# A change to a kernel

A Trainium2 kernel in raw Bass. Each change is traced through the code before it is run; then its result is given, and at the end why.

## The inputs

From the reference program:

~~~python
D_MODEL = 1024
BATCH = 1
SEQ = 256
DEPTH = 2
EPS = 1e-6
NEG_INF = -1e30
FORCE_SCORE = 1e9
HEAD_DIM = 64
ATT_SCALE = HEAD_DIM ** -0.5
NSA_HEADS = 8
NSA_KV_GROUPS = 2
NSA_HPG = NSA_HEADS // NSA_KV_GROUPS
CMP_LEN = 32
CMP_STRIDE = 16
CMP_HIDDEN = 2 * HEAD_DIM
SEL_LEN = 64
SEL_TOPN = 16
WINDOW = 512
NSA_QBLOCK = 64
SB_HEADS = 8
SB_QBLOCK = 128
NSA_Q_W = NSA_HEADS * HEAD_DIM
NSA_KV_W = NSA_KV_GROUPS * HEAD_DIM
NSA_GATE_W = 3 * NSA_HEADS
SB_W = SB_HEADS * HEAD_DIM
ATT_SPLIT_W = [NSA_Q_W] + [NSA_KV_W] * 6 + [NSA_GATE_W] + [SB_W] * 3
ATT_IN_W = sum(ATT_SPLIT_W)
ATT_OUT_W = NSA_Q_W + SB_W
HGRN_EXPAND = 128
HGRN_HEADS = D_MODEL // HGRN_EXPAND
HGRN_DK = HGRN_EXPAND
HGRN_W = HGRN_HEADS * HGRN_DK
HGRN_DV = D_MODEL // HGRN_HEADS
HGRN_CHUNK = 64
REC_IN_W = 2 * HGRN_W + 2 * HGRN_HEADS * HGRN_DV
MOE_GROUPS = 4
MOE_EPG = 8
MOE_EXPERTS = MOE_GROUPS * MOE_EPG
MOE_TOPK = 2
MOE_FF = 256
N_ATT = (DEPTH + 1) // 2
N_REC = DEPTH // 2
~~~

The reference program's inputs, by name, type and shape:

~~~text
x: float32 [1, 256, 1024]
norm_mix: float32 [2, 1024]
norm_ffn: float32 [2, 1024]
att_w_in: float32 [1, 1024, 2840]
att_w_out: float32 [1, 1024, 1024]
cmp_pe_k: float32 [1, 32, 64]
cmp_w1_k: float32 [1, 2048, 128]
cmp_w2_k: float32 [1, 128, 64]
cmp_pe_v: float32 [1, 32, 64]
cmp_w1_v: float32 [1, 2048, 128]
cmp_w2_v: float32 [1, 128, 64]
rec_w_in: float32 [1, 1024, 4096]
rec_lb_logits: float32 [2, 1024]
rec_gnorm: float32 [1, 128]
rec_w_out: float32 [1, 1024, 1024]
moe_w_grp: float32 [2, 1024, 4]
moe_b_grp: float32 [2, 4]
moe_w_exp: float32 [2, 1024, 32]
moe_b_exp: float32 [2, 32]
moe_w_gate: float32 [2, 32, 1024, 256]
moe_w_up: float32 [2, 32, 1024, 256]
moe_w_down: float32 [2, 32, 256, 1024]
final_norm: float32 [1024]
~~~

## The kernel

This version passes the check below. Parts that the changes do not touch are left out, as marked.

~~~python
from contextlib import ExitStack
import concourse.bass as bass
from concourse import mybir
F32 = mybir.dt.float32
F32R = mybir.dt.float32r
I32 = mybir.dt.int32
ALU = mybir.AluOpType
ACT = mybir.ActivationFunctionType
AX = mybir.AxisListType
P = 128
T = 256
TT = T // P
D = 1024
KD = D // P
NL = 2
# ... lines 16 to 28 left out
NE = GR * EPG
FF = 256
KF = FF // P
QE = 4
CAP = P // QE
NQ = NE // QE
PASS_MAX = T // CAP
# ... lines 36 to 38 left out
assert SPARE == QE == KD // 2
# ... lines 40 to 52 left out
def ring_plan():
    needed, loads = [], []
    last_use, count = [-1] * NU, [0] * NU
    for u, pick in enumerate(RING_SLOT):
# ... lines 57 to 60 left out
    for l, end in ((0, ATT_UNITS), (1, ATT_UNITS + REC_UNITS)):
        for slot, need in zip(FIRST_SLOTS[l] + DOWN_SLOTS[l][:1], FIRST_NEEDED[l] + (DOWN_NEEDED[l],)):
            assert need == max(u for u in range(end) if RING_SLOT[u] == slot) + 1
# ... lines 64 to 72 left out
CMP_PRODUCT = {"pe": 1, "hidden": 2, "turned": 3, "kv": 4, "scores": 5, "pT": 6, "pv": 8}
CMP_STEP = {"pe": 1, "rows": 3, "inner": 4, "h": 7, "shifted": 8, "p": 10}
READY = {"ident": 1, "eps": 2, "kv2_zero": 3, "later": 4, "rec": 5, "rec_zero": 7}
class Chain:
    def __init__(self, eng, semaphore, base=0):
        self.eng, self.semaphore, self.base, self.n = eng, semaphore, base, 0
# ... lines 79 to 104 left out
def hybrid_trunk(nc, x, norm_mix, norm_ffn, att_w_in, att_w_out, cmp_pe_k, cmp_w1_k, cmp_w2_k, cmp_pe_v,
                 cmp_w1_v, cmp_w2_v, rec_w_in, rec_lb_logits, rec_gnorm, rec_w_out, moe_w_grp, moe_b_grp,
                 moe_w_exp, moe_b_exp, moe_w_gate, moe_w_up, moe_w_down, final_norm, out):
    ctx = ExitStack()
    with ctx:
# ... lines 110 to 145 left out
        passes_f = sb("passes_f", [P, PASS_MAX])
        passes = [sb(f"passes{l}", [1, 1], I32) for l in range(NL)]
# ... lines 148 to 225 left out
        def rounded(name, shape, place, at=0):
            return nc.alloc_sbuf_tensor_at(name, shape, F32R, offset=address[place] + at)
# ... lines 228 to 260 left out
        slots = a(TT, QE, CAP)
        logit_rows = slots.rearrange("p t e c -> p (t e c)")
        slots_share = a(TT, QE, CAP)
# ... lines 264 to 267 left out
        hidT = a(KF, P)
# ... lines 269 to 271 left out
        gatheredT = xT[:, 0:4, :].rearrange("p k t -> p (k t)").rearrange("p (k c) -> p k c", k=KD)
        y_rows = xT[:, 4:8, :].rearrange("p k t -> p (k t)")
        block = ctx.enter_context(nc.Block())
        def arrival(u):
            return s[f"unit{RING_SLOT[u]}_loaded"], 32 * RING_LOADS[u]
        def load(sp, dst, parts, arrived):
            for i, (part, src) in enumerate(parts):
                sp.dma_start(part(dst), src).then_inc(arrived if i < 2 else s["cmp_w1_rest"], 16)
        def load_ring(sp, u, parts):
            if RING_NEEDED[u] and not BASE_REC <= u < BASE_REC + FIRST_REC:
                sp.wait_ge(s["unit_used"], RING_NEEDED[u])
            load(sp, ring[:, RING_SLOT[u], :], parts, arrival(u)[0])
        def gate_up_slots(l, parity):
            return [spare[:, e, :] if parity else ring[:, FIRST_SLOTS[l][e], :] for e in range(QE)]
        def down_slots(l, last=False):
            return [ring[:, i, :] for i in (FIRST_SLOTS[l][2:] if last else DOWN_SLOTS[l])]
        def cols(w, c0, n):
            v = w.rearrange("(p k) n -> p k n", k=KD)[:, :, c0:c0 + n]
            half = KD // 2
            return [(lambda r, i=i: r[:, 0:KD * n].rearrange("p (k n) -> p k n", k=KD)[:, i * half:(i + 1) * half, :],
                     v[:, i * half:(i + 1) * half, :]) for i in range(2)]
        def out_cols(w, c0):
            v = w.rearrange("(j p) n -> p j n", p=P)[:, :, c0:c0 + 512]
            return [(lambda r, i=i: r.rearrange("p (j n) -> p j n", n=512)[:, 4 * i:4 * i + 4, :],
                     v[:, 4 * i:4 * i + 4, :]) for i in range(2)]
        def first_units(l):
            wg = moe_w_gate[l].rearrange("(q e) (p c r) f -> q c p e (r f)", e=QE, p=P, c=KD // 2)
            wu = moe_w_up[l].rearrange("(q e) (p c r) f -> q c p e (r f)", e=QE, p=P, c=KD // 2)
            for c in range(KD // 2):
                yield [(lambda r, i=i: r.rearrange("p (w e f) -> p w e f", w=2, e=QE)[:, i], w[0][c])
                       for i, w in enumerate((wg, wu))]
        def load_gate_up(sp, l, q, parity, e):
            half = KD * FF
            for i, w in enumerate((moe_w_gate, moe_w_up)):
# ... lines 306 to 317 stand in the diff
                sp.dma_start(h[:, t, :], x[0, t * P:(t + 1) * P, :]).then_inc(s[f"x_loaded{t}"], 16)
            att, w_out = att_w_in[0], att_w_out[0]
            def blocks(width, *pieces):
                parts, at = [], 0
                for c0, n in pieces:
                    parts.append((lambda r, at=at, n=n: r[:, 0:KD * width].rearrange("p (k n) -> p k n", k=KD)
                                  [:, :, at:at + n], att.rearrange("(p k) n -> p k n", k=KD)[:, :, c0:c0 + n]))
                    at += n
                return parts
            plan = [cols(att, 0, 512), blocks(512, (C_KC, 3 * P), (C_KW, P)),
                    blocks(WG, (C_VS, P), (C_VW, WG - P)),
                    [(lambda r, i=i, odd=odd: r.rearrange("p (w j n) -> p w j n", w=2, n=P)[odd * DH:(odd + 1) * DH, i],
                      w[0].rearrange("(j odd d) n -> odd d j n", odd=2, d=DH)[odd])
                     for i, w in enumerate((cmp_w1_k, cmp_w1_v)) for odd in range(2)],
                    cols(att, C_QB, 512), cols(att, C_KB, 512), cols(att, C_VB, 512),
                    out_cols(w_out, 0), out_cols(w_out, 512)]
            assert len(plan) == ATT_UNITS
            for u, parts in enumerate(plan):
                load_ring(sp, u, parts)
            rec, w_out = rec_w_in[0], rec_w_out[0]
            plan_rec = [cols(rec, c, 512) for c in (1024, 1536, 0, 512, 2048, 2560, 3072, 3584)]
            plan_rec += [out_cols(w_out, 0), out_cols(w_out, 512)]
            assert len(plan_rec) == REC_UNITS
            more = 0
            for l in range(NL):
                if l:
                    for i, parts in enumerate(plan_rec):
                        if i < 2:
                            sp.wait_ge(s["gate_up0"], NQ * more + NQ - 1)
                        elif i < FIRST_REC:
                            sp.wait_ge(s["down0"], NQ * more + NQ)
                        load_ring(sp, BASE_REC + i, parts)
                first = list(first_units(l))
                def load_first(c):
                    sp.wait_ge(s["unit_used"], FIRST_NEEDED[l][c])
                    load(sp, gate_up_slots(l, 0)[c], first[c], s[f"first_loaded{c}"])
                for c in range(3):
                    load_first(c)
                free = [(s["nsa_pv"], 8), (s["sb_pv"], SB_H)] if l == 0 else [(s["a_used"], 1), (s["recT_psum"], 4)]
                for e in range(QE):
                    if e % 2 == 0:
                        sp.wait_ge(*free[e // 2])
                    load_gate_up(sp, l, 1, 1, e)
                load_first(3)
                sp.wait_ge(s["unit_used"], DOWN_NEEDED[l])
                load_down(sp, l, 0)
                for e in range(QE):
                    if e < QE - 1:
                        sp.wait_ge(s["first_used"], 3 * l + e + 1)
                    else:
                        sp.wait_ge(s[f"gate_up{l}"], 1)
                    load_gate_up(sp, l, 2, 0, e)
                sp.wait_ge(s[f"down{l}"], 1)
                load_down(sp, l, 1)
                def later_pair(i):
                    for q, parity in ((2 * i + 1, 1), (2 * i + 2, 0)):
                        sp.wait_ge(s[f"gate_up{l}"], q - 1)
                        for e in range(QE):
                            load_gate_up(sp, l, q, parity, e)
                        sp.wait_ge(s[f"down{l}"], q - 1)
                        load_down(sp, l, q - 1)
                with sp.Fori(1, 3) as i:
                    later_pair(i)
                sp.wait_ge(s[f"gate_up{l}"], NQ - 2)
                for e in range(QE):
                    load_gate_up(sp, l, NQ - 1, 1, e)
# ... lines 384 to 390 stand in the diff
                    with sp.Fori(0, more) as r:
                        with sp.Fori(0, NQ // 2) as i:
                            for parity in range(2):
                                q = 2 * i + parity
                                sp.wait_ge(s[f"down{l}"], q + NQ * (r + 1))
                                for e in range(QE):
                                    load_gate_up(sp, l, q, parity, e)
                                load_down(sp, l, q)
            for t in range(TT):
                sp.wait_ge(s["xg_done"], 2 * 2 * NL + t + 1)
                sp.dma_start(out[0, t * P:(t + 1) * P, :], xg[:, t, :]).then_inc(s["out_done"], 16)
            sp.wait_ge(s["out_done"], 16 * TT)
        @block.gpsimd
        def _(pool):
            link = Chain(pool, s["pool_chain"])
            def gain_load(v):
                src = [norm_mix[0], norm_ffn[0], norm_mix[1], norm_ffn[1], final_norm][v]
                if v:
                    pool.wait_ge(s["xg_done"], TT * v)
                pool.dma_start(gain[:, :], src.partition_broadcast(P)).then_inc(s["gain_loaded"], 16)
            def route_load(l):
                if l:
                    pool.wait_ge(s["route_used"], l)
                pool.dma_start(w_route[:, :, 0:GR], moe_w_grp[l].rearrange("(p k) n -> p k n", k=KD))\
                    .then_inc(s["route_loaded"], 16)
                pool.dma_start(w_route[:, :, GR:GR + NE], moe_w_exp[l].rearrange("(p k) n -> p k n", k=KD))\
                    .then_inc(s["route_loaded"], 16)
                pool.dma_start(b_route[0:GR, :], moe_b_grp[l].rearrange("(n one) -> n one", one=1))\
                    .then_inc(s["route_loaded"], 16)
                pool.dma_start(b_route[GR:GR + NE, :], moe_b_exp[l].rearrange("(n one) -> n one", one=1))\
                    .then_inc(s["route_loaded"], 16)
            def clear_rows(l):
                pool.wait_ge(s["mix_psum"], 8 * l + 8)
# ... lines 424 to 515 left out
        START, FIRST, SECOND, ROUTE, NORM = 16, 8, 3, 19, 10
# ... lines 517 to 520 left out
        def _(act):
# ... lines 522 to 572 left out
            for i, pe in enumerate((cmp_pe_k, cmp_pe_v)):
                act.dma_start(pe_rows[0:LP, i, :], pe[0].rearrange("(j two) d -> j (two d)", two=2))\
                    .then_inc(s["cmp_small"], 16)
            for i, w in enumerate((cmp_w2_k, cmp_w2_v)):
# ... lines 577 to 584 left out
            def proj(n):
# ... lines 586 to 590 left out
                elif n == 2:
# ... lines 592 to 600 left out
                elif n == 4:
                    act.activation(vsw[:, 0, :], src[:, 0:280], ACT.Copy).then_inc(s["proj_even"], 1)
                elif n == 6:
                    act.activation(qbT[:, 0:2, :], src.rearrange("p (a t) -> p a t", a=2), ACT.Copy,
                                   scale=DH ** -0.5).then_inc(s["proj_even"], 1)
                elif n == 8:
                    act.activation(kbT[:, 0:2, :], src.rearrange("p (a t) -> p a t", a=2), ACT.Copy)\
                        .then_inc(s["proj_even"], 1)
                elif n == 10:
# ... lines 610 to 663 left out
                    exp_ln(0)
                n = PROJ_AT.get(u)
                if n in (6, 8, 10):
                    proj(n)
                if n in (6, 7, 8, 9):
                    act.wait_ge(s["proj_psum"], n + 1)
                    for r in (2 * n - 8, 2 * n - 7):
                        split_high(U_QB, r)
                if u == 0:
                    act.wait_ge(s["cmp_product"], CMP_PRODUCT["pT"])
                    act.activation(pcT, bank(3).rearrange("p (g t) -> p g t", g=2), ACT.Copy)\
                        .then_inc(s["cmp_pT_done"], 1)
                act.wait_ge(s["nsa_pT"], u + 1)
                if u >= 2:
                    act.wait_ge(s["nsa_pv"], u - 1)
                act.activation(probsT[:, u % 2, 0, :], bank(2), ACT.Copy).then_inc(s["nsa_pT_even"], 1)
            act.wait_ge(s["nsa_pv"], 8)
            for g in range(NSA_G):
                act.activation(mix_hi[:, 2 * g:2 * g + 2, :], bank(6 + g).rearrange("p (a t) -> p a t", a=2),
                               ACT.Copy).then_inc(s["oT_high"], 1)
            exp_ln(1)
            for hd in range(SB_H):
                if hd + 2 < SB_H:
                    exp_ln(hd + 2)
                if hd < 4:
                    split_mix(0, hd)
                act.wait_ge(s["sb_e"], hd + 1)
                if hd >= 3:
                    act.wait_ge(s["sb_pv"], (hd - 3) // 2 * 2 + 2)
                act.activation(za[:, hd % 3, :], bank(SB_BANKS[hd])[:, 0:384], ACT.Exp).then_inc(s["sb_a"], 1)
            def route(l):
                act.wait_ge(s["route_diff"], l + 1)
                for t in range(TT):
                    act.activation(route_t[:, 3, t, 0:GR], logit[:, t, 0:GR], ACT.Exp,
# ... lines 698 to 707 stand in the diff
                act.wait_ge(s[f"egate{l}"], 3 * n + 1)
                act.activation(egate, egate, ACT.Ln, bias=1.0).then_inc(s[f"egate{l}"], 1)
                act.wait_ge(s[f"egate{l}"], 3 * n + 2)
                act.activation(egate, egate, ACT.Exp, scale=-1.0).then_inc(s[f"egate{l}"], 1)
            def turned(l, n):
                act.wait_ge(s[f"hid_psum{l}"], n + 1)
                act.activation(hidT, bank(4)[:, 0:FF].rearrange("p (j c) -> p j c", j=KF), ACT.Copy)\
                    .then_inc(s[f"hidT{l}"], 1)
                act.activation(shareT, bank(4)[:, FF:2 * FF].rearrange("p (t c) -> p t c", t=TT), ACT.Copy)\
                    .then_inc(s[f"shareT{l}"], 1)
            def rows(l, n):
                act.wait_ge(s[f"down{l}"], n + 1)
                act.activation(y_rows[:, 0:512], bank(5), ACT.Copy).then_inc(s[f"y_rows{l}"], 1)
            def body(l, n):
                gathered(l, n)
                turned(l, n - 1)
                silu(l, n)
# ... lines 725 to 748 stand in the diff
            def split_rec(r):
                if r == 0:
                    act.wait_ge(s["down0"], NQ * more + NQ)
                elif r >= 4:
                    act.wait_ge(s["rec_psum"], r - 3 if r < 20 else r // 2 * 2 - 2)
                split_high(BASE_REC, r)
            for t in range(TT):
                norm(2, t, square_moe)
            for t in range(TT):
                split_rec(t)
                xT_half(2, t)
            for r in (2, 3):
                split_rec(r)
            act.wait_ge(s["lb_diff"], 1)
            act.activation(lbt[:, 0:2, :], lbt[:, 0:2, :], ACT.Exp).then_inc(s["lb_exp"], 1)
            def f_exp(m):
                act.activation(rA[:, 2 * m:2 * m + 2, :], bank(4 + m).rearrange("p (a t) -> p a t", a=2), ACT.Exp)\
                    .then_inc(s["rec_f"], 1)
            def log_f(hh):
                sl = slice(4 * hh, 4 * hh + 4)
                act.wait_ge(s["rec_key"], 2 * hh + 2)
                act.activation(rC[:, sl, :], rA[:, sl, :], ACT.Ln, bias=1.0, scale=-1.0)\
                    .then_inc(s["rec_logf"], 1)
            def decay_exps(hh, first):
                sl = slice(4 * hh, 4 * hh + 4)
                if first:
                    act.wait_ge(s["rec_cum"], hh + 1)
                    act.activation(r3[:, sl, :], rB[:, sl, :], ACT.Exp).then_inc(s["rec_exps"], 1)
                    act.wait_ge(s["rec_rel"], hh + 1)
                    act.activation(r1[:, sl, :], rC[:, sl, :], ACT.Exp).then_inc(s["rec_exps"], 1)
                else:
                    act.activation(r2[:, sl, :], rC[:, sl, :], ACT.Exp, scale=-1.0).then_inc(s["rec_exps"], 1)
                    act.wait_ge(s["rec_left"], hh + 1)
# ... lines 782 to 846 left out
        def _(dve):
            link = Chain(dve, s["dve_chain"])
            def norm(v, t):
# ... lines 850 to 854 left out
                rows, dst, g = h[:, t, :], xg[:, t, :], gain[:, :]
                if v < 2 * NL:
                    rows = rows.rearrange("p (j k) -> p j k", k=KD)
                    dst = xg_parts[:, t].rearrange("p k j -> p j k")
                    g = g.rearrange("p (j k) -> p j k", k=KD)
                dve.scalar_tensor_tensor(out=dst, in0=rows, scalar=norm_rstd[:, v, t:t + 1],
# ... lines 861 to 885 left out
            def proj(n):
# ... lines 887 to 892 left out
                elif n == 3:
                    ins = dve.tensor_copy(ksw, pair)
                elif n == 5:
                    ins = dve.tensor_copy(vsw[:, 1, :], src[:, 0:280])
                elif n == 9:
# ... lines 898 to 916 left out
            dve.wait_ge(s["cmp_product"], CMP_PRODUCT["turned"])
# ... lines 918 to 964 left out
            def scale(u):
                t, br, half, nk = u // 4, u // 2 % 2, u % 2, P * (u // 4 + 1)
# ... lines 967 to 969 left out
                gate = gates[:, t, c:c + NSA_H].rearrange("p (g i) -> p g i", g=NSA_G)[:, :, 2 * half:2 * half + 2]
# ... lines 971 to 1076 left out
                dve.tensor_tensor(member[:, :, :], chosen[:, 0], chosen[:, 1], ALU.add)\
                    .then_inc(s["member_done"], 1)
                dve.wait_ge(s["slot_psum"], l + 1)
                dve.wait_ge(s["member_done"], l + 1)
                link(dve.scalar_tensor_tensor(out=slot_of[:, :, :],
                                              in0=bank(6)[:, 0:TT * NE].rearrange("p (t e) -> p t e", t=TT),
                                              scalar=1.0, in1=member[:, :, :], op0=ALU.add, op1=ALU.mult))
            def shares_and_rounds(l):
                dve.wait_ge(s["route_exp"], 3 * (l + 1))
                link(dve.tensor_scalar(route_s[:, 10, :], route_s[:, 5, :], 1.0, None, ALU.add))
                link(dve.tensor_tensor(route_s[:, 11, :], route_s[:, 10, :], route_s[:, 1, :], ALU.mult))
                link(dve.reciprocal(weight[:, 0, :], route_s[:, 11, :]))
                link(dve.tensor_tensor(weight[:, 1, :], weight[:, 0, :], route_s[:, 5, :], ALU.mult))
                link(dve.tensor_tensor(route_t[:, 1], chosen[:, 0], spread(weight[:, 0, :], 2, NE), ALU.mult))
                link(dve.tensor_tensor(share[:, :, :], chosen[:, 1], spread(weight[:, 1, :], 2, NE), ALU.mult))
                link(dve.tensor_tensor(share[:, :, :], share[:, :, :], route_t[:, 1], ALU.add))
                dve.wait_ge(s["total_psum"], l + 1)
                link(dve.tensor_reduce(route_s[:, 8, 0:1], bank(7)[:, 0:NE], AX.X, ALU.max))
                for i in range(PASS_MAX - 1):
                    link(dve.tensor_scalar(passes_f[:, i:i + 1], route_s[:, 8, 0:1], float(CAP * (i + 1)), None,
                                           ALU.is_gt))
                link(dve.tensor_reduce(route_s[:, 9, 0:1], passes_f[:, 0:PASS_MAX - 1], AX.X, ALU.add))
                link(dve.tensor_copy(passes[l][:, :], route_s[0:1, 9, 0:1]))
                dve.sem_inc(s["route_used"], 1)
                dve.sem_inc(s["passes_ready"], 1)
            def expert_columns(table, q):
                return table[:, :, bass.ds(QE * q, QE)].unsqueeze(3).broadcast_to([P, TT, QE, CAP])
            def add_rows(l, m, done):
                dve.wait_ge(s[f"added{l}"], 4 * m + 4)
                for i, b in enumerate(COMBINE_BANKS):
                    t, half = divmod(i, 2)
                    v = h[:, t, half * 512:(half + 1) * 512]
                    dve.wait_ge(s[f"combined{l}"], 4 * m + i + 1)
                    dve.tensor_tensor(v, bank(b), v, ALU.add).then_inc(done, 1)
# ... lines 1111 to 1120 stand in the diff
            def silu(l, n):
                dve.wait_ge(s[f"egate{l}"], 3 * n + 3)
                dve.tensor_tensor(hid_t, bank(3)[:, 0:FF], egate, ALU.mult).then_inc(s[f"hid{l}"], 1)
                dve.wait_ge(s[f"hid{l}"], 2 * n + 1)
                dve.tensor_tensor(hid, bank(3)[:, FF:2 * FF], hid_t, ALU.mult).then_inc(s[f"hid{l}"], 1)
            def rows(l, n):
                dve.wait_ge(s[f"down{l}"], n + 1)
                dve.tensor_copy(y_rows[:, 512:D], bank(6)).then_inc(s[f"y_rows{l}"], 1)
            def body(l, n, last=False):
                gathered(l, n, n)
                add_rows(l, n - 2, s[f"added{l}"])
                silu(l, n)
                if not last:
                    place(l, n + 1)
                rows(l, n - 1)
            def experts(l):
                dve.sem_inc(s[f"added{l}"], 4)
# ... lines 1138 to 1171 stand in the diff
                if l == 0:
                    xT_half(2, 0)
                    split_low(dve, BASE_REC, 0, "rec")
                    xT_half(2, 1)
                    for t in range(TT):
                        x_low(2, t)
                    split_low(dve, BASE_REC, 2, "rec")
            add_mix(0, (0, 1, 4, 5))
            experts(0)
            dve.wait_ge(s["lb_psum"], 1)
            link(dve.tensor_copy(lb, bank(7)[:, 0:2 * RH]))
            link(dve.tensor_tensor(lbt[:, 2, :], lb[:, 0:RH], lb[:, RH:], ALU.max))
            link(dve.tensor_tensor(lbt[:, 0, :], lb[:, 0:RH], lbt[:, 2, :], ALU.subtract))
            dve.tensor_tensor(lbt[:, 1, :], lb[:, RH:], lbt[:, 2, :], ALU.subtract).then_inc(s["lb_diff"], 1)
            dve.wait_ge(s["lb_exp"], 1)
            link(dve.tensor_tensor(lbt[:, 2, :], lbt[:, 0, :], lbt[:, 1, :], ALU.add))
            link(dve.reciprocal(lbt[:, 3, :], lbt[:, 2, :]))
            link(dve.tensor_tensor(lbt[:, 0, :], lbt[:, 0, :], lbt[:, 3, :], ALU.mult))
            def key(m):
                v = rA[:, 2 * m:2 * m + 2, :]
                dve.wait_ge(s["rec_f"], m + 1)
                link(dve.tensor_scalar(v, v, 1.0, None, ALU.add))
                link(dve.reciprocal(v, v))
                dve.tensor_tensor(v, v, spread(lbt[:, 0, 2 * m:2 * m + 2], 2, T), ALU.mult)\
                    .then_inc(s["rec_key"], 1)
            def cumulate(hh):
                sl = slice(4 * hh, 4 * hh + 4)
                flat_cum = rB[:, sl, :].rearrange("p h t -> p (h t)")
                dve.wait_ge(s["rec_logf"], hh + 1)
                dve.tensor_tensor_scan(flat_cum, reset, rC[:, sl, :].rearrange("p h t -> p (h t)"), 0.0,
                                       ALU.mult, ALU.add).then_inc(s["rec_cum"], 1)
                dve.wait_ge(s["rec_cum"], hh + 1)
                cum = flat_cum.rearrange("p (g i) -> p g i", i=CH)
                dve.tensor_tensor(rC[:, sl, :].rearrange("p h (c i) -> p (h c) i", i=CH), cum,
# ... lines 1206 to 1224 left out
            for m in range(16):
# ... lines 1226 to 1229 left out
                elif m < 8:
# ... lines 1231 to 1274 left out
        def _(pe):
# ... lines 1276 to 1278 left out
            def transposes(v, t):
                for half in range(2):
                    pe.wait_ge(s["xg_done"], TT * v + t + 1)
                    for k in range(4):
                        last = pe.transpose(bank(2 * t + half)[:, k * P:(k + 1) * P], xg_parts[:, t, 4 * half + k, :],
                                            ident[:, :])
                    last.then_inc(s["xT_psum"], 1)
            def keep_clock(n, b):
                for _ in range(n):
                    pe.matmul(bank(b)[:, 0:P], ident[:, :], ident[:, :], start=True, stop=True)
            pe.wait_ge(s["const_ready"], READY["ident"])
            keep_clock(START, 7)
            for t in range(TT):
                transposes(0, t)
            keep_clock(FIRST, 7)
# ... lines 1294 to 1305 left out
            def three(dst, ready, a_hi, a_lo, b_hi, b_lo, a_first):
# ... lines 1307 to 1312 left out
                if ready is not None:
# ... lines 1314 to 1320 left out
            def proj(n):
# ... lines 1322 to 1332 left out
                elif n in (4, 5):
# ... lines 1334 to 1337 left out
                elif n in (6, 7, 8, 9):
# ... lines 1339 to 1377 left out
            pe.wait_ge(s["cmp_step"], CMP_STEP["rows"])
# ... lines 1379 to 1399 left out
            def nsa_scores(u):
                t, br, half, nk = u // 4, u // 2 % 2, u % 2, P * (u // 4 + 1)
# ... lines 1402 to 1406 left out
                for j in range(2):
                    for g in range(NSA_G):
                        last = pe.matmul(bank(4 + g)[:, j * nk:(j + 1) * nk], q_of(g * HPG + 2 * half + j, t),
# ... lines 1410 to 1422 left out
            def nsa_pv(u):
                t, br, half = u // 4, u // 2 % 2, u % 2
# ... lines 1425 to 1427 left out
                for kb in range(t + 1):
                    for g in range(NSA_G):
                        acc = bank(6 + g).rearrange("p (a t) -> p a t", a=2)
                        for par in range(2):
                            i = 2 * g + par
                            last = pe.matmul(acc[par * DH:(par + 1) * DH, half, t * P:(t + 1) * P],
# ... lines 1434 to 1437 left out
            def sb_z(pair):
# ... lines 1439 to 1442 left out
                elif pair == 2:
                    pe.wait_ge(s["oT_low"], 2)
                elif pair == 3:
# ... lines 1446 to 1525 left out
            def mix(l, base, banks, tile_ready=None):
# ... lines 1527 to 1540 left out
                for t in range(TT):
                    transposes(2 * l + 1, t)
                    pe.wait_ge(s["xT_front"], TT * (2 * l + 1) + t + 1)
                    pe.wait_ge(s["xT_back"], TT * (2 * l + 1) + t + 1)
                    for k in range(KD):
                        last = pe.matmul(bank(4 + 2 * t)[k % 2 * 64:k % 2 * 64 + GR + NE, 0:P], w_route[:, k, :],
                                         xT[:, k, t * P:(t + 1) * P], start=(k < 2), stop=(k >= KD - 2))
                    last.then_inc(s["route_psum"], 1)
                    if t == 0:
                        keep_clock(SECOND, 7)
            pe.wait_ge(s["oT_high"], 2)
            pe.wait_ge(s["oT_low"], 4)
            pe.wait_ge(s["sb_a"], SB_H)
            mix(0, U_WO, (0, 1, 4, 5))
            def route(l):
                pe.wait_ge(s["route_rows"], 2 * TT * (l + 1))
                pe.wait_ge(s["const_ready"], READY["later"])
                for t in range(TT):
                    last = pe.matmul(logit[:, t, :], logit_rows[:, t * P:(t + 1) * P], both_halves[:, :],
                                     start=True, stop=True)
                last.then_inc(s["route_logit"], 1)
                keep_clock(ROUTE, 3)
                pe.wait_ge(s["member_done"], l + 1)
                both = member[:, :, :].rearrange("p t e -> p (t e)")
                pe.matmul(bank(6)[:, 0:2 * NE], earlier[:, :], both, start=True, stop=True, skip_group_check=True)
                pe.matmul(bank(6)[:, NE:2 * NE], ones[:, :], member[:, 0, :], start=False, stop=True,
                          skip_group_check=True).then_inc(s["slot_psum"], 1)
                pe.matmul(bank(7)[:, 0:NE], ones[:, :], member[:, 0, :], start=True, stop=False)
                pe.matmul(bank(7)[:, 0:NE], ones[:, :], member[:, 1, :], start=False, stop=True)\
                    .then_inc(s["total_psum"], 1)
            def combine(l, m, gathers=None):
                pe.wait_ge(s[f"shareT{l}"], m + 1)
                pe.wait_ge(s[f"y_rows{l}"], 2 * m + 2)
                for i, b in enumerate(COMBINE_BANKS):
                    t, half = divmod(i, 2)
                    if i == 2 and gathers is not None:
# ... lines 1577 to 1585 stand in the diff
                    if k % 4 == 3:
                        last.then_inc(s[f"gathered{l}"], 1)
            def gate_up(l, n, e, k, w):
# ... lines 1589 to 1596 stand in the diff
                        for e in range(QE):
                            last = gate_up(l, 0, e, 2 * c + r, w[:, :, e, r, :])
                    last.then_inc(s["first_used" if c < KD // 2 - 1 else f"gate_up{l}"], 1)
            def later_gate_up(l, n, parity):
                pe.wait_ge(s[f"gatheredT{l}"], 2 * n + 2)
                pe.wait_ge(s[f"gate_up_loaded{l}_{parity}"], 64 * (n + parity))
                w = [v.rearrange("p (w k f) -> p w k f", w=2, k=KD) for v in gate_up_slots(l, parity)]
                for k in range(KD):
                    for e in range(QE):
                        last = gate_up(l, n, e, k, w[e][:, :, k, :])
                last.then_inc(s[f"gate_up{l}"], 1)
            def turn_shares(l, n):
                pe.wait_ge(s[f"slots_share{l}"], n + 1)
                for t in range(TT):
                    pe.transpose(bank(4)[:, FF + t * P:FF + (t + 1) * P],
                                 slots_share[:, t].rearrange("p e c -> p (e c)"), ident[:, :])
            def turn_hidden(l, n):
                pe.wait_ge(s[f"hid{l}"], 2 * n + 2)
                for j in range(KF):
# ... lines 1616 to 1629 stand in the diff
                                             hidT[:, j, e * CAP:(e + 1) * CAP],
                                             w[e // 2][:, e % 2, j, c * 512:(c + 1) * 512],
                                             start=(j == 0), stop=(j == KF - 1))
                last.then_inc(s[f"down{l}"], 1)
            def body(l, n, parity):
                pe.wait_ge(s[f"added{l}"], 4 * n - 4)
                gather(l, n)
                combine(l, n - 2, gathers=n)
                turn_hidden(l, n - 1)
                later_gate_up(l, n, parity)
                down(l, n - 1)
                pe.wait_ge(s[f"shareT{l}"], n)
                turn_shares(l, n)
            def experts(l):
                route(l)
# ... lines 1645 to 1680 stand in the diff
            pe.wait_ge(s["rec_small"], 32)
            pe.transpose(bank(7)[:, 0:2 * RH], lb_rows[0:2 * RH, :], ident[0:2 * RH, 0:2 * RH])\
                .then_inc(s["lb_psum"], 1)
            pe.wait_ge(s["xT_front"], 6)
            pe.wait_ge(s["xT_back"], 6)
            for m in range(8):
                if m == 3:
                    pe.wait_ge(s["lb_diff"], 1)
                b = bank(m + 4 if m < 4 else m - 4)
                for i in range(2):
                    r = 2 * m + i
                    if i:
                        pe.wait_ge(s["w_low_pool"], LOW_POOL["rec"] + m + 1)
                    else:
                        pe.wait_ge(s["w_low_dve"], LOW_DVE["rec"] + m + 1)
                    three(b[:, i * T:(i + 1) * T], (s["x_lo_done"], 2 * TT) if r == 0 else None,
                          lambda k: quarter_hi(r)[:, k, :], lambda k: quarter_lo(BASE_REC, r)[:, k, :],
                          lambda k: x_hi[:, k, :], lambda k: x_lo[:, :, k, :], False).then_inc(s["rec_psum"], 1)
                if m % 2:
                    free_units(1)
            for m in range(8, 16):
                if m == 8:
                    pe.wait_ge(s["rec_f"], 4)
                if m >= 12:
                    pe.wait_ge(s["rec_v"], m - 11)
                pe.wait_ge(s["w_low_dve"], LOW_DVE["rec"] + m + 1)
                pe.wait_ge(s["w_low_pool"], LOW_POOL["rec"] + m + 1)
                high, low = half_parts(BASE_REC, m)
                for t in range(TT):
                    three(bank(4 + m % 4)[:, t * 256:(t + 1) * 256], None,
                          lambda k: x_hi[:, k, t * P:(t + 1) * P], lambda k: x_lo[:, t, k, :],
                          lambda k: high[:, k, :], lambda k: low[:, k, :], True).then_inc(s["rec_psum"], 1)
                if m % 2:
                    free_units(1)
# ... lines 1715 to 1717 left out
            for b in range(4):
                t, half = b // 2, b % 2
                for i in range(4):
                    last = pe.transpose(bank(b)[:, i * P:(i + 1) * P], rD[:, 4 * half + i, t * P:(t + 1) * P],
# ... lines 1722 to 1725 left out
            for b in range(4):
                t, half = b // 2, b % 2
                pe.wait_ge(s["rec_gate"], b + 1)
                for i in range(4):
                    hd = 4 * half + i
# ... lines 1731 to 1766 left out
            for b in range(4):
                t, half = b // 2, b % 2
                pe.wait_ge(s["o_done"], 4 * b + 4)
                for i in range(4):
                    d = (4 * half + i) * P
# ... lines 1772 to 1776 left out
_INS = ["x", "norm_mix", "norm_ffn", "att_w_in", "att_w_out", "cmp_pe_k", "cmp_w1_k", "cmp_w2_k", "cmp_pe_v",
        "cmp_w1_v", "cmp_w2_v", "rec_w_in", "rec_lb_logits", "rec_gnorm", "rec_w_out", "moe_w_grp", "moe_b_grp",
        "moe_w_exp", "moe_b_exp", "moe_w_gate", "moe_w_up", "moe_w_down", "final_norm"]
# ... lines 1780 to 1792 left out
~~~

## The check

Each version is built for the chip and then run in the instruction-level simulator with its race detector on. The run must end, and the outputs must be finite and agree with the reference within bounds. A version can fail by a data race, a semaphore race, a deadlock, NaN or inf, wrong values, a read of memory that it has not written, or a refusal by the build. The simulator fills memory that was never written with NaN and refuses most reads of bytes that still belong to an earlier tile.

## Change 1, to the kernel above

~~~diff
--- before.py
+++ after.py
@@ -306,12 +306,19 @@
                 sp.dma_start(gate_up_slots(l, parity)[e][:, i * half:(i + 1) * half],
                              w[l].rearrange("(q e) (p r) f -> q e p (r f)", e=QE, p=P)[q][e])\
                     .then_inc(s[f"gate_up_loaded{l}_{parity}"], 16)
-        def load_down(sp, l, q, last=False):
+        def load_down(sp, l, q):
             half = KF * D
             for e in range(QE):
-                sp.dma_start(down_slots(l, last)[e // 2][:, e % 2 * half:(e % 2 + 1) * half],
+                sp.dma_start(down_slots(l)[e // 2][:, e % 2 * half:(e % 2 + 1) * half],
                              moe_w_down[l].rearrange("(q e) (p j) n -> q e p (j n)", e=QE, p=P)[q][e])\
-                    .then_inc(s["last_down_loaded" if last else f"down_loaded{l}"], 16)
+                    .then_inc(s[f"down_loaded{l}"], 16)
+        def load_last_down(sp, l):
+            v = moe_w_down[l].rearrange("(q e) (p j) n -> q j p e n", e=QE, p=P)[NQ - 1]
+            for j in range(KF):
+                for i, slot in enumerate(down_slots(l, True)):
+                    sp.dma_start(slot.rearrange("p (e j n) -> p e j n", e=2, j=KF)[:, :, j, :],
+                                 v[j][:, 2 * i:2 * i + 2, :])\
+                        .then_inc(s[f"down_loaded{l}" if j else "last_down_front"], 16)
         @block.sync
         def _(sp):
             for t in range(TT):
@@ -384,7 +391,7 @@
                 sp.wait_ge(s[f"down{l}"], NQ - 2)
                 load_down(sp, l, NQ - 2)
                 sp.wait_ge(s[f"gate_up{l}"], NQ - 1)
-                load_down(sp, l, NQ - 1, last=True)
+                load_last_down(sp, l)
                 sp.wait_ge(s["passes_ready"], l + 1)
                 more = sp.value_load(passes[l][0:1, 0:1], min_val=0, max_val=PASS_MAX - 1)
                 with sp.If(more > 0):
@@ -698,10 +705,10 @@
                                    bias=route_s[:, 0, t:t + 1], accum_out=route_s[:, 1, t:t + 1])\
                         .then_inc(s["route_exp"], 1)
                 act.activation(route_s[:, 5, :], route_s[:, 4, :], ACT.Exp).then_inc(s["route_exp"], 1)
-            def gathered(l, n):
+            def gathered(l, n, first=False):
                 act.wait_ge(s[f"gathered{l}"], 2 * n + 1)
                 act.activation(gatheredT[:, 0:4, :], bank(0).rearrange("p (k c) -> p k c", k=4), ACT.Copy)\
-                    .then_inc(s[f"gatheredT{l}"], 1)
+                    .then_inc(s["first_front" if first else f"gatheredT{l}"], 1)
             def silu(l, n):
                 act.wait_ge(s[f"gate_up{l}"], n + 1)
                 act.activation(egate, bank(3)[:, 0:FF], ACT.Exp, scale=-1.0).then_inc(s[f"egate{l}"], 1)
@@ -725,24 +732,24 @@
                 rows(l, n - 1)
             def experts(l):
                 route(l)
-                gathered(l, 0)
+                gathered(l, 0, first=True)
                 silu(l, 0)
                 body(l, 1)
                 with act.Fori(1, NQ // 2) as i:
                     body(l, 2 * i)
                     body(l, 2 * i + 1)
-                turned(l, NQ - 1)
-                rows(l, NQ - 1)
                 act.wait_ge(s["passes_ready"], l + 1)
                 more = act.value_load(passes[l][0:1, 0:1], min_val=0, max_val=PASS_MAX - 1)
+                turned(l, NQ - 1)
                 with act.If(more > 0):
                     with act.Fori(0, more) as r:
                         with act.Fori(0, NQ) as q:
                             n = q + NQ * (r + 1)
+                            rows(l, n - 1)
                             gathered(l, n)
                             silu(l, n)
                             turned(l, n)
-                            rows(l, n)
+                rows(l, NQ * more + NQ - 1)
                 return more
             mix_and_norm(0)
             more = experts(0)
@@ -1111,10 +1118,10 @@
             def place(l, q):
                 dve.tensor_tensor(slots, iota_slot[:, :].unsqueeze(1).unsqueeze(1).broadcast_to([P, TT, QE, CAP]),
                                   expert_columns(slot_of, q), ALU.is_equal).then_inc(s[f"slots{l}"], 1)
-            def gathered(l, n, q):
+            def gathered(l, n, q, first=False):
                 dve.wait_ge(s[f"gathered{l}"], 2 * n + 2)
                 dve.tensor_copy(gatheredT[:, 4:8, :], bank(1).rearrange("p (k c) -> p k c", k=4))\
-                    .then_inc(s[f"gatheredT{l}"], 1)
+                    .then_inc(s[f"gatheredT{l}"], 2 if first else 1)
                 dve.wait_ge(s[f"slots{l}"], n + 1)
                 dve.tensor_tensor(slots_share, slots, expert_columns(share, q), ALU.mult)\
                     .then_inc(s[f"slots_share{l}"], 1)
@@ -1138,34 +1145,36 @@
                 route(l)
                 place(l, 0)
                 shares_and_rounds(l)
-                gathered(l, 0, 0)
+                gathered(l, 0, 0, first=True)
+                dve.wait_ge(s[f"slots_share{l}"], 1)
+                place(l, 1)
                 silu(l, 0)
-                place(l, 1)
                 gathered(l, 1, 1)
+                dve.wait_ge(s[f"slots_share{l}"], 2)
+                place(l, 2)
                 silu(l, 1)
-                place(l, 2)
                 rows(l, 0)
                 with dve.Fori(1, NQ // 2 - 1) as i:
                     body(l, 2 * i)
                     body(l, 2 * i + 1)
                 body(l, NQ - 2)
                 body(l, NQ - 1, last=True)
-                add_rows(l, NQ - 2, s[f"added{l}"])
-                rows(l, NQ - 1)
                 dve.wait_ge(s["passes_ready"], l + 1)
                 more = dve.value_load(passes[l][0:1, 0:1], min_val=0, max_val=PASS_MAX - 1)
+                add_rows(l, NQ - 2, s[f"added{l}"])
                 with dve.If(more > 0):
                     with dve.Fori(0, more) as r:
                         dve.tensor_scalar(slot_of[:, :, :], slot_of[:, :, :], -float(CAP), None, ALU.add)\
                             .then_inc(s[f"next_round{l}"], 1)
                         with dve.Fori(0, NQ) as q:
                             n = q + NQ * (r + 1)
+                            rows(l, n - 1)
+                            add_rows(l, n - 1, s[f"added{l}"])
                             dve.wait_ge(s[f"next_round{l}"], r + 1)
                             place(l, q)
                             gathered(l, n, q)
                             silu(l, n)
-                            add_rows(l, n - 1, s[f"added{l}"])
-                            rows(l, n)
+                rows(l, NQ * more + NQ - 1)
                 add_rows(l, NQ * more + NQ - 1, s["h_done"])
                 for t in range(TT):
                     norm(2 * l + 2, t)
@@ -1577,9 +1586,11 @@
                         pe.wait_ge(s[f"gatheredT{l}"], 2 * gathers + 2)
                     pe.matmul(bank(b), shareT[:, t, :], y_rows[:, half * 512:(half + 1) * 512],
                               start=True, stop=True).then_inc(s[f"combined{l}"], 1)
-            def gather(l, n):
+            def gather(l, n, between=None):
                 pe.wait_ge(s[f"slots{l}"], n + 1)
                 for k in range(KD):
+                    if k == KD // 2 and between is not None:
+                        between()
                     for t in range(TT):
                         last = pe.matmul(bank(k // 4)[:, k % 4 * P:(k % 4 + 1) * P], xg_parts[:, t, k, :],
                                          slots[:, t].rearrange("p e c -> p (e c)"), start=(t == 0), stop=(t == TT - 1))
@@ -1589,8 +1600,10 @@
                 return pe.matmul(bank(3)[e * CAP:(e + 1) * CAP, :].rearrange("p (w f) -> p w f", w=2),
                                  gatheredT[:, k, e * CAP:(e + 1) * CAP], w, start=(k == 0), stop=(k == KD - 1))
             def first_gate_up(l):
-                pe.wait_ge(s[f"gatheredT{l}"], 2)
+                pe.wait_ge(s["first_front"], l + 1)
                 for c in range(KD // 2):
+                    if c == KD // 4:
+                        pe.wait_ge(s[f"gatheredT{l}"], 2)
                     pe.wait_ge(s[f"first_loaded{c}"], 32 * (l + 1))
                     w = gate_up_slots(l, 0)[c].rearrange("p (w e r f) -> p w e r f", w=2, e=QE, r=2)
                     for r in range(2):
@@ -1616,14 +1629,17 @@
                     last = pe.transpose(bank(4)[:, j * P:(j + 1) * P], hid[:, j::KF], ident[:, :])
                 last.then_inc(s[f"hid_psum{l}"], 1)
             def down(l, n, last_quad=False, later_round=False):
-                counted = n if later_round else n + 1
                 pe.wait_ge(s[f"hidT{l}"], n + 1)
                 if last_quad:
-                    pe.wait_ge(s["last_down_loaded"], 64 * (l + 1))
+                    pe.wait_ge(s["last_down_front"], 32 * (l + 1))
+                elif later_round:
+                    pe.wait_ge(s[f"down_loaded{l}"], 64 * n + 32)
                 else:
-                    pe.wait_ge(s[f"down_loaded{l}"], 64 * counted)
+                    pe.wait_ge(s[f"down_loaded{l}"], 64 * (n + 1))
                 w = [v.rearrange("p (e j n) -> p e j n", e=2, j=KF) for v in down_slots(l, last_quad)]
                 for j in range(KF):
+                    if last_quad and j:
+                        pe.wait_ge(s[f"down_loaded{l}"], 64 * (NQ - 1) + 32)
                     for c in range(2):
                         for e in range(QE):
                             last = pe.matmul(bank(5 + c)[e * CAP:(e + 1) * CAP, :],
@@ -1645,36 +1661,35 @@
                 gather(l, 0)
                 first_gate_up(l)
                 turn_shares(l, 0)
-                gather(l, 1)
-                turn_hidden(l, 0)
+                gather(l, 1, between=lambda: turn_hidden(l, 0))
+                down(l, 0)
                 later_gate_up(l, 1, 1)
-                down(l, 0)
                 pe.wait_ge(s[f"shareT{l}"], 1)
                 turn_shares(l, 1)
                 with pe.Fori(1, NQ // 2) as i:
                     body(l, 2 * i, 0)
                     body(l, 2 * i + 1, 1)
+                pe.wait_ge(s["passes_ready"], l + 1)
+                more = pe.value_load(passes[l][0:1, 0:1], min_val=0, max_val=PASS_MAX - 1)
                 pe.wait_ge(s[f"added{l}"], 4 * NQ - 4)
                 combine(l, NQ - 2)
                 turn_hidden(l, NQ - 1)
                 down(l, NQ - 1, last_quad=True)
-                pe.wait_ge(s["passes_ready"], l + 1)
-                more = pe.value_load(passes[l][0:1, 0:1], min_val=0, max_val=PASS_MAX - 1)
+                combine(l, NQ - 1)
+                if l == 0:
+                    keep_clock(NORM, 3)
                 with pe.If(more > 0):
                     with pe.Fori(0, more) as r:
                         with pe.Fori(0, NQ // 2) as i:
                             for parity in range(2):
                                 n = 2 * i + parity + NQ * (r + 1)
-                                pe.wait_ge(s[f"added{l}"], 4 * n)
+                                pe.wait_ge(s[f"added{l}"], 4 * n + 4)
                                 gather(l, n)
                                 later_gate_up(l, n, parity)
-                                combine(l, n - 1)
                                 turn_shares(l, n)
                                 turn_hidden(l, n)
                                 down(l, n, later_round=True)
-                combine(l, NQ * more + NQ - 1)
-                if l == 0:
-                    keep_clock(NORM, 3)
+                                combine(l, n)
             experts(0)
             for t in range(TT):
                 transposes(2, t)
~~~

### Trace

1. The hunks, in order.
   - `load_down` loses `last`. `load_last_down` issues four DMAs: j=0 increments `last_down_front`, j=1 increments `down_loaded{l}`.
   - The SP call site switches to `load_last_down`.
   - Act's first `gathered` increments `first_front`, not `gatheredT{l}`. Act's `turned`/`rows` for the last quad move around the value load and into the loop.
   - DVE's first `gathered` increments `gatheredT` by 2. `place(l, 1)` and `place(l, 2)` move before `silu`, with `slots_share` waits. `rows`/`add_rows` move in the later rounds.
   - PE: `gather` gains `between`; `first_gate_up` waits in two parts; `down` waits by new counts; `down(l, 0)` precedes `later_gate_up(l, 1, 1)`; `combine` moves before the If and to the end of each later trip.

2. New names. `s["first_front"]` and `s["last_down_front"]` need entries in `s`, whose construction is left out. The printed lines do not decide this. Their increments are printed: Act adds 1 per layer to `first_front`, against `l + 1`; two DMAs of 16 per layer reach `last_down_front`, against `32 * (l + 1)`. The counts agree.

3. Shape of the last load. The destination `slot...[:, :, j, :]` is [128, 2, 1024], and so is `v[j][:, 2 * i:2 * i + 2, :]`. Row `p*KF + j` goes to part j, the layout that `down` reads. Both slots receive j=0 before the front count is full. Each access stays in its partition row, so operands and bytes are in order.

4. First gather counts. `gatheredT` goes to 2 on DVE's copy alone; Act's half is covered by `first_front`. `first_gate_up` does c=0,1, i.e. k=0..3, after Act's half, then waits for `gatheredT` 2 for k=4..7. Quad 1 brings it to 4 by one from Act and one from DVE, matching `2 * n + 2`. Is `slots` overwritten too soon by `place(l, 1)`? `gathered` waited for PE's count 2 and `slots_share` 1 is waited for, so both readers are done. The same holds for `place(l, 2)` with 4 and 2.

5. `turn_hidden(l, 0)` inside `gather(l, 1)`: does it form a cycle? It needs `hid` 2 from DVE's `silu(0)`, which precedes `gathered(1)` on DVE and needs only Act's `silu(0)`, which needs `gate_up` 1. Act then wants `gathered` 3, already given by k=3. `down(l, 0)` needs `hidT` 1 from Act's `turned(0)` after that, and load 64, issued by SP before it waits for `gate_up` 1. No cycle appears. Bank 4's hidden and share columns are disjoint, and both writes are PE's in order.

6. The tail combine. `combine(l, 7)` overwrites banks that `add_rows(6)` reads. Its wait `y_rows` 16 needs DVE's `rows(7)`, which stands behind `add_rows(6)`. VectorE's queue is strict FIFO by the Trainium skill's TensorE page, so the banks are free. Act's `turned(7)` precedes the If, and `rows(7)` is either the first act of the loop or the line after it, so `y_rows` is supplied either way.

7. Later rounds, n=8: DVE does `rows(7)` and `add_rows(7)`, taking `added` from 32 to 36; PE waits for `4 * 8 + 4` = 36. Then gather, gate-up, shares, hidden, down, combine(8). Act does rows(7), gathered(8), silu(8), turned(8). At n=9 PE waits for 40, which follows add_rows(8). After the loop `rows` and `add_rows` of the final n close the count. `keep_clock(NORM, 3)` writes bank 3 after DVE finished the hidden product, since `hid` 16 was waited for. No loss here.

8. `down_loaded{l}` totals, with `NE` = 32 and `NQ` = 8. Quads 0..5 bring 6*64 = 384. `load_down(sp, l, 6)` adds 64, total 448. The last load adds 2*16 = 32, total 480. PE's last quad waits for 64*7+32 = 480 at j=1. A later n=8 waits for 64*8+32 = 544 = 480+64. The totals match.

9. Can the 448 wait of `down(l, 6)` be met by other increments? SP's order is `wait_ge(down, 6)`, `load_down(6)`, `wait_ge(gate_up, 7)`, `load_last_down`. On PE, body 6 runs `later_gate_up(6)`, which makes `gate_up` 7, and then `down(5)`, which makes `down` 6. So once SP passes `down` 6, the `gate_up` 7 wait is already met. It issues `load_down(6)` and the last load back to back, with no wait on `down_loaded` or on `down` 7 between.

10. Six DMAs on `down_loaded{l}` can then be in flight from 384: four of quad 6 (64) and two of quad 7's j=1 (32). PE body 7 reaches `pe.wait_ge(s["down_loaded0"], 448)`. Two DMAs of quad 6 plus both j=1 DMAs give 384+32+32 = 448, and the wait passes with quad 6's other weights absent. Does issue on one SP queue order them? The Trainium skill's DMA page says completion is not FIFO per issuing engine, and warns that DMAs in flight sharing a semaphore can fill each other's count. So the queue closes nothing.

11. Is there a consumer wait elsewhere that closes it? Before the change the loads of quads 1 to 6 went out after `down{l}` of the preceding quad, whose PE wait had consumed the whole count: `load_down(1)` after `down` 1, `load_down(6)` after `down` 6. The final load used `last_down_loaded`. The `last_down_front` DMAs are separate and order nothing for j=1. SP has no wait for `down` 7 before the j=1 DMAs, so the hazard remains in both layers, independent of `more`.

12. Weighing: the ordering moves on Act, DVE and PE close with explicit waits or FIFO order. The shared `down_loaded{l}` does not: the 448 wait can be met by increments of two loads with nothing ordering them. That is a semaphore race, found at the wait itself; a premature read of quad 6's weights would be its consequence. The declaration of the two names is the remaining unknown. The forecast is a semaphore race in the first layer's quad 6.

Verdict before the run: it fails with a semaphore race (chance of passing: 12 in 100).

### Result

The version failed with a semaphore race.

~~~text
SemaphoreRace: PE (I-4548) waits for semaphore $116 down_loaded0 >= 448, which can be met by SP (I-232) (incremented it to 400), SP (I-233) (incremented it to 416), SP (I-234) (incremented it to 432), SP (I-235) (incremented it to 448) and also by SP (I-234) (incremented it to 432), SP (I-235) (incremented it to 448), SP (I-239) (incremented it to 464), SP (I-240) (incremented it to 480): on hardware the wait may pass after either.
~~~

## Trying a fix

Steps 9 to 11 found it: SP I-232 to I-235 are quad 6's four loads, I-239 and I-240 the two j=1 loads, so down_loaded0 >= 448 has two fillings. The repair must count j=1 elsewhere; last_down_loaded, which the passing kernel used, is free, and both dependent PE counts lose 32.

~~~diff
--- before.py
+++ after.py
@@ -319,5 +319,5 @@
                     sp.dma_start(slot.rearrange("p (e j n) -> p e j n", e=2, j=KF)[:, :, j, :],
                                  v[j][:, 2 * i:2 * i + 2, :])\
-                        .then_inc(s[f"down_loaded{l}" if j else "last_down_front"], 16)
+                        .then_inc(s["last_down_loaded" if j else "last_down_front"], 16)
         @block.sync
         def _(sp):
@@ -1634,5 +1634,5 @@
                     pe.wait_ge(s["last_down_front"], 32 * (l + 1))
                 elif later_round:
-                    pe.wait_ge(s[f"down_loaded{l}"], 64 * n + 32)
+                    pe.wait_ge(s[f"down_loaded{l}"], 64 * n)
                 else:
                     pe.wait_ge(s[f"down_loaded{l}"], 64 * (n + 1))
@@ -1640,5 +1640,5 @@
                 for j in range(KF):
                     if last_quad and j:
-                        pe.wait_ge(s[f"down_loaded{l}"], 64 * (NQ - 1) + 32)
+                        pe.wait_ge(s["last_down_loaded"], 32 * (l + 1))
                     for c in range(2):
                         for e in range(QE):
~~~

With j=1 counted apart, only quad 6's four loads can raise `down_loaded{l}` from 384 to 448. Each layer adds 32 to `last_down_loaded`, matching `32 * (l + 1)`. Later rounds start at 448, so n=8 waits for 512 = 64 * 8. The name's declaration lies in left-out lines, likely unchanged from the passing kernel. A second fault in the reordered tail or later rounds could still show, but their printed waits close. Chance of passing: 85 in 100.

The patched version passed the check.

The pass confirms that the 448 wait is unambiguous and that `last_down_loaded` resolves; its declaration was a guess at left-out lines. The patch cures the fault, keeping the j=0/j=1 split and overlap. "both dependent PE counts lose 32" is false: only `64 * n + 32` does; the other, 480, becomes `32 * (l + 1)` on another semaphore. "The repair must count j=1 elsewhere" is too strong: a wait on SP for `down_loaded{l}` at 448 before the j=1 DMAs would also order their increments after the counted ones (not tried). Whether later rounds ran is not shown; the patched version was not run on a chip.

## Why change 1 failed

The rule is the message's: a wait must not be satisfiable by two different sets of increments. The Trainium skill's DMA page supports it: completion is not FIFO per issuing engine, and DMAs in flight on one semaphore can fill each other's count.

Before the change the last quad had its own semaphore, which protected quad 6's wait. A chip could be harmed: the matmuls of quad 6 could read two experts' weights before they land (not run).

The trace in hindsight. The forecast was right. Step 10 decided it, with the alternative set that the message prints; step 9 showed that no wait on SP orders the j=1 increments after those of quad 6. Step 8 had matched only totals, and step 10 went past that.

Step 2 left the declarations of `first_front` and `last_down_front` open; the version was built and run as far as the race report, so both names resolved. Step 6 speaks of the combine banks, whose list `COMBINE_BANKS` is left out, and leans on VectorE queue order. The patched version keeps those moved lines, and its pass settles for the check, not for the chip, those that ran.

To carry over. When a change puts a load, or part of one, onto a semaphore that an earlier load already uses, and a wait counts the earlier load without the new one, check that the new increments are ordered after that wait, or after the increments that this wait counts. Matching totals do not show that.
